# A change to a kernel

A Trainium2 kernel in raw Bass. Each change is traced through the code before it is run; then its result is given, and at the end why.

## The inputs

From the reference program:

~~~python
D_MODEL = 1024
BATCH = 1
SEQ = 512
DEPTH = 2
HGRN_HEADS = 4
HGRN_DK = D_MODEL // (2 * HGRN_HEADS)
HGRN_DV = D_MODEL // (2 * HGRN_HEADS)
RET_HEADS = 4
RET_DK = D_MODEL // (2 * RET_HEADS)
RET_DV = D_MODEL // (2 * RET_HEADS)
LIN_CHUNK = 64
EVEN_COLS = [HGRN_HEADS * HGRN_DK, HGRN_HEADS * HGRN_DK, HGRN_HEADS * HGRN_DV, HGRN_HEADS * HGRN_DV,
             RET_HEADS * RET_DK, RET_HEADS * RET_DK, RET_HEADS * RET_DV, RET_HEADS * RET_DV]
EVEN_MIX_OUT = HGRN_HEADS * HGRN_DV + RET_HEADS * RET_DV
NSA_HD = 64
NSA_HEADS = D_MODEL // NSA_HD
NSA_KV_GROUPS = 2
CMP_BLOCK = 32
CMP_STRIDE = 16
SLC_BLOCK = 64
SLC_TOPN = 16
WINDOW = 512
Q_BLOCK = 128
KVW = NSA_KV_GROUPS * NSA_HD
ODD_COLS = [NSA_HEADS * NSA_HD, KVW, KVW, KVW, KVW, KVW, KVW, 3 * NSA_HEADS]
FFN_HIDDEN = ((8 * D_MODEL // 3 + 255) // 256) * 256
N_EVEN = (DEPTH + 1) // 2
N_ODD = DEPTH // 2
RMS_EPS = 1e-6
NEG_INF = -1e30
FORCE_SCORE = 1e9
GRID_W = 64
CTX_LEN = 256
HEAD_DIM = 64
def setup_inputs(seed=0):
    out = dict(first_inputs(seed))
    for name, value in second_inputs(seed + 1).items():
        if name != "x":
            out[name + "_2"] = value
    return out
def setup_inputs(seed=0):
    import zlib
    import numpy as np
    out = dict(_drawn_inputs(seed))
    spreads = {}
    factors = {'ffn_norm': 2.9,
     'final_norm': 2.957,
     'hgrn_lower_bounds': 8.0,
     'hgrn_out_norm': 5.912,
     'ret_out_norm': 5.916,
     'cmp_pos_k': 64.0,
     'ctx_2': 4.413,
     'ada_b_2': 2.771,
     'diff_lambda_2': 8.0,
     'diff_subln_g_2': 64.0,
     'q_norm_g_2': 39.863,
     'k_norm_g_2': 34.915,
     'conv_b_2': 23.494,
     'cmp_pos_v': 7.491,
     'cmp_w1_k': 4.456,
     'cmp_w2_k': 4.784}
    for name, (base, spread) in spreads.items():
        noise = np.random.default_rng([zlib.crc32(name.encode()), seed]).standard_normal(out[name].shape)
        drawn = base * np.exp(spread * noise) if base else spread * noise
        out[name] = __import__('jax').numpy.asarray(drawn.astype(out[name].dtype))
    for name, factor in factors.items():
        out[name] = (out[name] * factor).astype(out[name].dtype)
    return out
~~~

## The kernel

This version passes the check below. Parts that the changes do not touch are left out, as marked.

~~~python
from contextlib import ExitStack
import numpy as np
import concourse.bass as bass
from concourse import mybir
F32 = mybir.dt.float32
F32R = mybir.dt.float32r
U32 = mybir.dt.uint32
ACT = mybir.ActivationFunctionType
ALU = mybir.AluOpType
AX = mybir.AxisListType
P = 128
T = 512
TT = T // P
# ... lines 14 to 16 left out
NK = CTX + T
# ... lines 18 to 21 left out
NC = T // CMP_STRIDE - CMP_BLOCK // CMP_STRIDE + 1
# ... lines 23 to 48 left out
def with_ada(name, first=0):
# ... lines 50 to 67 left out
NCP = 32
SLOPES = [2.0 ** (-8.0 * (h + 1) / NSA_HEADS) for h in range(NSA_HEADS)]
def counts_before(step):
    at, before = 0, {}
    for name, _ in PLAN:
        before[name] = at
# ... lines 74 to 77 left out
G_BEFORE = counts_before(lambda n: 8 if n in ("ret_in", "nsa_in", "attn_in", "conv_in") else 0)
NSA_JOBS = 8 * TT * 2
ATT_JOBS = 32
ROPE_TILES = [("aq", m) for m in range(4)] + [("ak", m) for m in range(4)] + [("bk", 0)] + [("bq", m) for m in range(4)]
# ... lines 82 to 89 left out
def program(nc, dram, out):
    with ExitStack() as ctx:
        def sem(name):
            return ctx.enter_context(nc.semaphore(name))
# ... lines 94 to 114 left out
        g_hi, g_lo = sb("g_hi", [P, KT, T], F32R), sb("g_lo", [P, KT, T], F32R)
# ... lines 116 to 126 left out
        banks = ctx.enter_context(nc.psum_tensor("banks", [P, 8, T], F32))
        psum = [banks[:, b, :] for b in range(8)]
        def table(name, rows=P, cols=P):
            return tab[0:rows, TAB[name]:TAB[name] + cols]
        ident, ones, half_ones, rot = (table(n) for n in ("ident", "ones", "half_ones", "rot"))
        eps = table("eps", cols=1)
        def v(name, k=0, rows=P):
            return vec[0:rows, VEC[name] + k:VEC[name] + k + 1]
        norm_items = [("sq", [P, KT, T]), ("s2", [P, T]), ("diag", [P, TT, P]),
                      ("r", [P, TT]), ("y", [P, KT, T])]
# ... lines 137 to 139 left out
        A = overlay("hgrn_", [("q", [P, 4, T]), ("k", [P, 4, T]), ("cum", [P, 4, T]), ("d", [P, 4, T]),
# ... lines 141 to 144 left out
        A["osq"], A["rstd"] = A["d"][:, 0, :], A["d"][:, 1, :]
        R = overlay("ret_", [("q", [P, 4, T]), ("k", [P, 4, T]), ("vt", [P, 4, T]), ("v", [P, 4, T]),
                             ("gate", [P, 4, T]), ("gamma", [P, 4, T]), ("attn", [P, 2, 1280]),
                             ("o", [P, 2, T]), ("osq", [P, T]), ("rstd", [P, T])])
        low_items = [("q", [P, 8, T]), ("ks", [P, 2, T]), ("kw", [P, 2, T]), ("raw", [P, 4, T]), ("vs", [P, TT, P]),
                     ("vw", [P, TT, P]), ("flat", [P, 2, CMP_BLOCK, NC]), ("pc", [P, 2, 8, NCP]), ("kc", [P, 2, NCP]),
# ... lines 151 to 156 stand in the diff
        S1 = overlay("nsa1_", [("w1", [P, 2, CMP_BLOCK, P]), ("w2", [P, 2, P]), ("pos", [P, 2, CMP_BLOCK]),
                               ("glw", [P, KT, 48]), ("tab", [P, T + 4 * NCP + 16 * 4 * NCP])], NSA_HIGH)
        S2 = overlay("nsa2_", [("s", [P, 3, 2, T]), ("pt", [P, 2, 2, T]), ("pct", [P, TT, 4, P])], NSA_HIGH)
        dist = S1["tab"][:, 0:T]
        cvalid = S1["tab"][:, T:T + 4 * NCP].rearrange("p (q c) -> p q c", q=TT)
        cbias = S1["tab"][:, T + 4 * NCP:].rearrange("p (q r m c) -> p q r m c", q=TT, r=2, m=8)
        keep = [("aq", [P, 4, T]), ("bq", [P, 4, T]), ("ak", [P, 4, NK]), ("bk", [P, 2, NK]),
                ("av", [P, KEY_TILES, T]), ("bv", [P, KEY_TILES, P]), ("ao", [P, 4, T]), ("lam", [P, 4]),
                ("nm", [P, 2, 2]), ("sum", [P, 2, 2]), ("r", [P, 2, 2])]
        B2 = overlay("attn_", keep)
        ATT_HIGH = sum(size_of(shape) for _, shape in keep)
# ... lines 168 to 174 stand in the diff
        w_hi_done, w_lo_done = sem("w_hi_done"), sem("w_lo_done")
        unit_done = sem("unit_done")
        bank_free = [sem(f"bank_free{s}") for s in range(2)]
        tab_in, x_in = sem("tab_in"), [sem(f"x_in{q}") for q in range(4)]
        mask_in, gamma_in = sem("mask_in"), sem("gamma_in")
        out_done = sem("out_done")
        dve_step, act_step = sem("dve_step"), sem("act_step")
        c_silu, c_hi, c_ready = sem("c_silu"), sem("c_hi"), sem("c_ready")
        ada_loaded, ada_done, ada_taken = sem("ada_loaded"), sem("ada_done"), sem("ada_taken")
        ada_added, ctx_added, ada_step, ctx_step = (sem(n) for n in ("ada_added", "ctx_added", "ada_step", "ctx_step"))
        acc_done = sem("acc_done")
        s1_done, s2_done = sem("s1_done"), sem("s2_done")
        rope_c, rope_ln, bk_copied = sem("rope_c"), sem("rope_ln"), sem("bk_copied")
        var_done, diag_done, scale_done, pool_step = (sem(n) for n in ("var_done", "diag_done", "scale_done",
                                                                      "pool_step"))
        sq_done, stat_done = sem("sq_done"), sem("stat_done")
        y_done, y_hi, h_ready = sem("y_done"), sem("y_hi"), sem("h_ready")
        hid_done, hid_hi, g_ready = sem("hid_done"), sem("hid_hi"), sem("g_ready")
        hg_act, hg_v, hg_f, hg_log, hg_cum = sem("hg_act"), sem("hg_v"), sem("hg_f"), sem("hg_log"), sem("hg_cum")
        lb_m, lb_e, tr_done, tr_copied = sem("lb_m"), sem("lb_e"), sem("tr_done"), sem("tr_copied")
        lv_d, lv_e, lv_x, lv_gram, lv_kept = (sem(n) for n in ("lv_d", "lv_e", "lv_x", "lv_gram", "lv_kept"))
        o_sum, o_sq, o_stat, o_done, o_hi = (sem(n) for n in ("o_sum", "o_sq", "o_stat", "o_done", "o_hi"))
        root_done, o_root = sem("root_done"), sem("o_root")
        nsa_in, att_in, ctx_in, ctx_h = sem("nsa_in"), sem("att_in"), sem("ctx_in"), sem("ctx_h")
        vt_done, vt_copied, gl_done, gl_ready = sem("vt_done"), sem("vt_copied"), sem("gl_done"), sem("gl_ready")
        flat_done, cmp_sum, cmp_act, cmp_out, cmp_kept = (sem(n) for n in ("flat_done", "cmp_sum", "cmp_act",
                                                                          "cmp_out", "cmp_kept"))
        c_s, c_sub, c_exp, c_p, c_turned, c_kept = (sem(n) for n in ("c_s", "c_sub", "c_exp", "c_p", "c_turned",
                                                                    "c_kept"))
        n_s, n_max, n_exp, n_p, n_t, n_tk, n_o = (sem(n) for n in ("n_s", "n_max", "n_exp", "n_p", "n_t", "n_tk",
                                                                  "n_o"))
        n_hi = sem("n_hi")
        a_s, a_max, a_exp, a_p, a_t, a_tk, a_o, a_hi = (sem(n) for n in ("a_s", "a_max", "a_exp", "a_p", "a_t",
                                                                        "a_tk", "a_o", "a_hi"))
        shift_done, mean_done, xc_done, x_new = sem("shift_done"), sem("mean_done"), sem("xc_done"), sem("x_new")
# ... lines 210 to 216 stand in the diff
        aux = sb_aux
        def rope_raw(kind, m):
            return {"aq": B2["aq"][:, m, :], "ak": B2["ak"][:, m, :], "bq": B2["bq"][:, m, :],
                    "bk": B3["bkt"][:]}[kind]
        def modcol(part, k, who=0):
# ... lines 222 to 247 left out
        def _(pool):
            steps = [0]
            def landed(ins):
                ins.then_inc(pool_step, 1)
                steps[0] += 1
                pool.wait_ge(pool_step, steps[0])
# ... lines 254 to 326 left out
            for n, (kind, m) in enumerate(ROPE_TILES):
                raw = rope_raw(kind, m)
# ... lines 329 to 341 left out
        def _(act):
            steps = [0]
            def landed(ins):
                ins.then_inc(act_step, 1)
                steps[0] += 1
                act.wait_ge(act_step, steps[0])
# ... lines 348 to 371 left out
            def pairs(name, body, first=0, count=None):
                p0 = PAIR0[name] + first
                p1 = PAIR0[name] + PAIRS[name] if count is None else p0 + count
                if p0 == 0:
# ... lines 376 to 380 left out
                    p0 = 1
# ... lines 382 to 425 left out
            def head_norm(n):
                bank = psum[6 + n % 2]
                B = A if n < 4 else R
# ... lines 429 to 496 left out
            pairs("nsa_in", nothing, first=4)
            act.wait_ge(gl_done, 1)
            act.activation(S["gates"][:], psum[2][:, 0:TT * 48].rearrange("p (q n) -> p q n", q=TT), ACT.Sigmoid)\
               .then_inc(gl_ready, 1)
# ... lines 501 to 509 stand in the diff
                    act.wait_ge(n_max, j + 1)
                    if j > 1:
                        act.wait_ge(n_p, 2 * j - 2)
                    for b in range(2):
                        s2 = S2["s"][:, j % 3, b, 0:W]
                        act.activation(s2, s2, ACT.Exp, bias=S["nm"][:, j % 2, b:b + 1],
                                       accum_out=S["sum"][:, j % 2, b:b + 1]).then_inc(n_exp, 1)
                if j > 1:
                    i = j - 2
                    W = P * ((i // 2) % TT + 1)
                    for b in range(2):
# ... lines 521 to 523 left out
                        act.activation(S2["pt"][:, i % 2, b, 0:W], psum[6 + b][:, 0:W], ACT.Copy).then_inc(n_tk, 1)
                    if i % 8 == 1 and i > 8:
                        m = i // 8 - 1
                        act.wait_ge(n_o, 8 * (m + 1))
                        act.activation(g_hi[:, m, :], psum[m % 2], ACT.Copy).then_inc(n_hi, 1)
            act.wait_ge(n_o, NSA_JOBS)
            act.activation(g_hi[:, 7, :], psum[1], ACT.Copy).then_inc(n_hi, 1)
# ... lines 531 to 535 left out
            def settle(k, bias, scale):
                act.activation(x[:, k, :], N["y"][:, k, :], ACT.Identity, scale=scale, bias=bias).then_inc(x_new, 1)
            def norm_mod(r, bias):
# ... lines 539 to 541 left out
                if r < 8:
                    for k in range(KT):
                        act.wait_ge(y_done, KT * r + k + 1)
                        scale, shift = modulation(r, k)
# ... lines 546 to 556 left out
            def rope_steps():
                act.wait_ge(vt_copied, 7)
                for u in range(5):
                    raw = rope_raw(*ROPE_TILES[8 + u])
# ... lines 561 to 572 left out
                for g in range(2):
                    for half in range(2):
                        act.activation(B2["bk"][64 * half:64 * half + 64, g, :], B3["bkt"][64 * g:64 * g + 64, :],
                                       ACT.Copy).then_inc(bk_copied, 1)
            pairs("attn_in", nothing)
            act.wait_ge(lam_sum, 1)
            act.activation(B2["lam"][:, 0:2], psum[2][:, 0:2], ACT.Exp).then_inc(lam_exp, 1)
            rope_steps()
            for j in range(ATT_JOBS + 2):
                if j < ATT_JOBS:
# ... lines 583 to 586 left out
                    for b in range(2):
                        act.wait_ge(a_max, 2 * j + b + 1)
                        src = banks[:, 2 + 2 * b:4 + 2 * b, :].rearrange("p a t -> p (a t)")[:, 0:NK]
                        act.activation(B4["e"][:, j % 3, b, :], src, ACT.Exp, bias=B2["nm"][:, j % 2, b:b + 1],
                                       accum_out=B2["sum"][:, j % 2, b:b + 1]).then_inc(a_exp, 1)
                if j > 1:
                    for t in TURNS[j - 2]:
# ... lines 594 to 596 left out
                        act.activation(B4["pt"][:, t % 2, :], turned, ACT.Copy).then_inc(a_tk, 1)
                        if O_READY_AT.get(t) is not None:
                            u, last = O_READY_AT[t]
                            act.wait_ge(a_o, last + 1)
                            dst = B2["ao"][:, u, :] if u < 4 else g_hi[:, u, :]
                            act.activation(dst, psum[u % 2], ACT.Copy).then_inc(a_hi, 1)
# ... lines 603 to 613 stand in the diff
            def mlp(layer):
                for g in range(4):
                    name = f"mlp{layer}_up{g}"
                    def hidden(i, s, m, base=HIDDEN_BEFORE[name]):
                        act.wait_ge(unit_done, 2 * i + s + 1)
                        act.activation(F["act"][:, s, :], psum[s], ACT.Relu).then_inc(bank_free[s], 1)
                        act.wait_ge(hid_done, base + m + 1)
                        act.activation(g_hi[:, bass.ds(m, 1), :], row(F["hid"][:, s, :]), ACT.Copy).then_inc(hid_hi, 1)
# ... lines 622 to 631 left out
            def take_c(i, s, m):
                if s == 0:
                    act.wait_ge(unit_done, 2 * i + 1)
                    act.activation(C["c"][:], psum[0], ACT.Copy).then_inc(bank_free[0], 1)
                else:
                    act.wait_ge(bank_free[1], i + 1)
            def gated(i, s, m):
                k = m - 16
                act.wait_ge(hid_done, HIDDEN_BEFORE["conv_in"] + k + 1)
                act.activation(g_hi[:, bass.ds(k, 1), :], row(C["hid"][:, s, :]), ACT.Copy).then_inc(hid_hi, 1)
# ... lines 642 to 648 left out
        def _(dve):
            steps = [0]
            def landed(ins):
                ins.then_inc(dve_step, 1)
                steps[0] += 1
                dve.wait_ge(dve_step, steps[0])
# ... lines 655 to 670 left out
            def pairs(name, body, first=0, count=None):
                p0 = PAIR0[name] + first
                p1 = PAIR0[name] + PAIRS[name] if count is None else p0 + count
                if p0 == 0:
# ... lines 675 to 678 left out
                    p0 = 1
# ... lines 680 to 719 left out
            def head_norm(n):
                bank = psum[6 + n % 2]
                B = A if n < 4 else R
# ... lines 723 to 793 left out
            def exponents(e):
                B = 1 << (e - 1)
                c0, c1 = halves(A["cum"], B)
# ... lines 797 to 823 left out
            for e in range(0, 11):
# ... lines 825 to 845 left out
                if 1 <= e < 10:
                    X = A["x0"] if e % 2 else A["x1"]
                    dve.wait_ge(lv_e, e)
                    B = 1 << (e - 1)
# ... lines 850 to 904 left out
            p0 = PAIR0["nsa_in"]
            slots = {0: 0, 1: 1, 3: 2, 5: 3}
            for u in range(6):
# ... lines 908 to 910 left out
                if u in slots:
                    dve.tensor_copy(S["raw"][:, slots[u], :], psum[s]).then_inc(bank_free[s], 1)
# ... lines 913 to 915 left out
            dve.wait_ge(bank_free[1], p0 + 7)
            for b in range(2):
                for a in range(2):
# ... lines 919 to 921 left out
                    dve.tensor_tensor(S["flat"][:, b, 16 * a:16 * a + 16, :], src, pos, ALU.add).then_inc(flat_done, 1)
# ... lines 923 to 925 left out
            for b in range(2):
                dve.wait_ge(vt_done, b + 1)
                dve.tensor_copy(S["vs" if b == 0 else "vw"][:], psum[6 + b].rearrange("p (q n) -> p q n", q=TT))\
# ... lines 929 to 934 left out
            dve.wait_ge(cmp_out, 2)
            out_v = psum[4][:, 0:NC].rearrange("p (o n) -> p o n", o=1).broadcast_to([P, 4, NC])
            dve.tensor_copy(S["vrep"][:, :, 0:NC], out_v).then_inc(cmp_kept, 1)
            dve.wait_ge(cmp_out, 3)
            for j in range(4):
# ... lines 940 to 967 stand in the diff
            for j in range(NSA_JOBS + 1):
                if j < NSA_JOBS:
                    m, qi, half = j // 8, (j // 2) % TT, j % 2
                    h, W = 2 * m + half, P * (qi + 1)
                    dve.wait_ge(n_s, j + 1)
# ... lines 973 to 975 left out
                    s2 = S2["s"][:, j % 3, :, 0:W]
                    sums = banks[:, 2 + 2 * (j % 2):4 + 2 * (j % 2), 0:W]
                    landed(dve.scalar_tensor_tensor(s2, far, -SLOPES[h], sums, ALU.mult, ALU.add))
                    dve.tensor_reduce(S["nm"][:, j % 2, :], s2, AX.X, ALU.max, negate=True).then_inc(n_max, 1)
                if j:
                    i = j - 1
                    m, qi, half = i // 8, (i // 2) % TT, i % 2
# ... lines 983 to 985 left out
                    landed(dve.reciprocal(r, S["sum"][:, i % 2, :]))
# ... lines 987 to 1060 left out
            for n in range(5):
                dve.wait_ge(vt_done, 2 + n + 1)
                bank = banks[:, 4 + 2 * (n % 2):6 + 2 * (n % 2), :].rearrange("p b t -> p (b t)")[:, 0:NK]
                bank = bank.rearrange("p (k n) -> p k n", n=P)
# ... lines 1065 to 1067 left out
            lc = B2["lam"]
# ... lines 1069 to 1073 left out
            def norm_rows(u):
                raw = rope_raw(*ROPE_TILES[8 + u])
# ... lines 1076 to 1078 left out
            for n, (kind, m) in enumerate(ROPE_TILES):
                if n >= 7 and n < 12:
                    norm_rows(n - 7)
                raw = rope_raw(kind, m)
# ... lines 1083 to 1087 left out
                dve.tensor_tensor(raw[:, w - T:w], sine, rope_cos[:, n % 2, :], ALU.add).then_inc(rope_done, 1)
            def low_out2(u):
                dve.wait_ge(a_hi, u + 1)
                dve.tensor_tensor(g_lo[:, u, :], psum[u % 2], g_hi[:, u, :].bitcast(F32), ALU.subtract)\
                   .then_inc(g_ready, 1)
            for j in range(ATT_JOBS + 1):
                if j < ATT_JOBS:
                    if j > 1:
                        dve.wait_ge(a_exp, 2 * j - 2)
                    for b in range(2):
                        dve.wait_ge(a_s, 2 * j + b + 1)
                        sums = banks[:, 2 + 2 * b:4 + 2 * b, :].rearrange("p a t -> p (a t)")[:, 0:NK]
                        dve.tensor_reduce(B2["nm"][:, j % 2, b:b + 1], sums, AX.X, ALU.max, negate=True)\
                           .then_inc(a_max, 1)
                if j:
                    i = j - 1
                    dve.wait_ge(a_exp, 2 * i + 2)
                    e, r = B4["e"][:, i % 3], B2["r"][:, i % 2, :]
                    landed(dve.reciprocal(r, B2["sum"][:, i % 2, :]))
                    if i < 16:
                        landed(dve.tensor_scalar(r[:, 1:2], r[:, 1:2], lc[:, 3:4], None, ALU.mult))
# ... lines 1109 to 1111 left out
                        dve.scalar_tensor_tensor(B4["comb"][:, i % 2, :], e[:, 0, :], r[:, 0:1], e[:, 1, :],
                                                 ALU.mult, ALU.add).then_inc(a_p, 1)
                    else:
                        for b in range(2):
                            dve.tensor_scalar(e[:, b, :], e[:, b, :], r[:, b:b + 1], None, ALU.mult).then_inc(a_p, 1)
# ... lines 1117 to 1130 stand in the diff
                    xm = x[:, bass.ds(m, 1), :]
                    dve.scalar_tensor_tensor(xm, row(psum[s]), mod[:, bass.ds(8 * part + m, 1), 0], xm,
                                             ALU.mult, ALU.add).then_inc(bank_free[s], 1)
                    if r:
                        dve.wait_ge(bank_free[s], i + 1)
                        dve.wait_ge(shift_done, r - 4)
                        dve.scalar_tensor_tensor(N["xc"][:, bass.ds(m, 1), :], row(psum[3]), -1.0 / P, xm,
                                                 ALU.mult, ALU.add).then_inc(xc_done, 1)
# ... lines 1139 to 1142 left out
            def mlp(layer):
                for g in range(4):
                    name = f"mlp{layer}_up{g}"
                    def hidden(i, s, m, base=HIDDEN_BEFORE[name]):
# ... lines 1147 to 1150 left out
                        dve.tensor_tensor(g_lo[:, bass.ds(m, 1), :], row(F["hid"][:, s, :]),
                                          g_hi[:, bass.ds(m, 1), :].bitcast(F32), ALU.subtract).then_inc(hid_lo, 1)
# ... lines 1153 to 1197 left out
        def _(pe):
            def unit(i, s, moving, kts=KT, fresh=None):
                pe.wait_ge(w_lo_done, 2 * i + s + 1)
                if not isinstance(i, int) or i > 0:
                    pe.wait_ge(bank_free[s], i)
                for bank, hi, lo in moving:
                    for n, k in enumerate(fresh[2][:kts] if fresh else range(kts)):
                        if fresh:
                            pe.wait_ge(fresh[0], fresh[1] + n + 1)
                        for a, (w, m) in enumerate(((w_hi, hi), (w_hi, lo), (w_lo, hi))):
                            mm = pe.matmul(bank, w[s][:, k, :], m[:, k, :], start=(n == 0 and a == 0),
                                           stop=(n == kts - 1 and a == 2))
                mm.then_inc(unit_done, 1)
            def ada_unit(name, i, first):
                if with_ada(name, first):
                    a = i - ada_skipped(name)
                    pe.wait_ge(ada_added, a + 1)
                    if not isinstance(a, int) or a > 0:
                        pe.wait_ge(ada_taken, a)
                    if PAIR0[name] < ADA_BOTH:
                        pe.matmul(psum[3][:, 1:2], ada_sum[:, 1, :], ones[:, 0:1], start=True, stop=True)
                    pe.matmul(psum[3][:, 0:1], ada_sum[:, 0, :], ones[:, 0:1], start=True, stop=True)\
                        .then_inc(ada_done, 1)
            IN_ORDER = tuple(range(KT))
            def pairs(name, hi, lo, kts=KT, first=0, count=None, fresh=None, r=None):
                p0 = PAIR0[name] + first
# ... lines 1224 to 1239 stand in the diff
                        mm = pe.matmul(psum[2][:, first + t:first + t + 1], acc[:, t * P:(t + 1) * P], ones[:, 0:1],
                                       start=True, stop=True)
                    return mm
                if r > 4:
                    pe.wait_ge(s1_done, r - 4)
                    token_sums(N["s1"], TT)
                    pe.matmul(psum[4], ones, N["s1"][:], start=True, stop=True).then_inc(mean_done, 1)
# ... lines 1247 to 1249 left out
                pe.matmul(psum[2], ones, N["diag"][:].rearrange("p t n -> p (t n)"), start=True, stop=True)\
                    .then_inc(scale_done, 1)
            def turn(B, name, n0, ready):
                pe.wait_ge(ada_taken, ready + 4)
                for h in range(4):
                    pe.wait_ge(bank_free[h % 2], ready + h // 2 + 1)
                    for t in range(TT):
                        mm = pe.transpose(psum[2 + h][:, t * P:(t + 1) * P], B[name][:, h, t * P:(t + 1) * P], ident)
                    mm.then_inc(tr_done, 1)
            def stat(n):
                B = A if n < 4 else R
# ... lines 1261 to 1263 left out
                pe.matmul(psum[4 + n % 2], ones, B["osq"][:], start=True, stop=True).then_inc(o_stat, 1)
# ... lines 1265 to 1268 left out
            for e in range(10):
# ... lines 1270 to 1274 left out
                for h in range(4):
# ... lines 1276 to 1278 left out
                    X = A["x0"] if e % 2 else A["x1"]
# ... lines 1280 to 1282 left out
                    if e < 8:
                        for t in range(TT):
                            mm = pe.matmul(grams[:, cols(t)], left[:, h, cols(t)], right[:, h, cols(t)],
                                           start=True, stop=True)
                    elif e == 8:
                        for t in (0, 2):
                            mm = pe.matmul(grams[:, cols(t // 2)], X[:, h, cols(t)], X[:, h, cols(t + 1)],
                                           start=True, stop=True)
                    else:
                        for t in (0, 1):
                            mm = pe.matmul(grams[:, cols(2 * t, 2)], X[:, h, cols(t)], X[:, h, cols(2, 2)],
# ... lines 1294 to 1296 left out
            for n in range(4):
# ... lines 1298 to 1300 left out
                for it in range(TT):
                    for jt in range(it + 1):
                        mm = pe.matmul(psum[6 + n % 2][:, it * P:(it + 1) * P], A["v"][:, n, jt * P:(jt + 1) * P],
# ... lines 1304 to 1309 left out
            for n in range(4):
# ... lines 1311 to 1319 left out
                for jt in range(TT):
                    pe.wait_ge(ret_a, 4 * n + jt + 1)
                    w = T - P * jt
                    mm = pe.matmul(psum[6 + n % 2][:, jt * P:T], R["v"][:, n, jt * P:(jt + 1) * P],
# ... lines 1324 to 1339 left out
            for qi in range(TT):
                for k in range(KT):
                    for a, part in enumerate((h_hi, h_lo)):
                        mm = pe.matmul(psum[2][:, 48 * qi:48 * qi + 48], part[:, k, qi * P:(qi + 1) * P].bitcast(F32),
                                       S1["glw"][:, k, :], start=(k == 0 and a == 0), stop=(k == KT - 1 and a == 1))
            mm.then_inc(gl_done, 1)
            p0 = PAIR0["nsa_in"]
            pe.wait_ge(bank_free[1], p0 + 7)
            for b in range(2):
                for t in range(TT):
                    mm = pe.transpose(psum[6 + b][:, t * P:(t + 1) * P], S["raw"][:, 2 + b, t * P:(t + 1) * P], ident)
                mm.then_inc(vt_done, 1)
            for b in range(2):
                pe.wait_ge(flat_done, 2 * b + 2)
                for k in range(CMP_BLOCK):
                    mm = pe.matmul(psum[4 + b][:, 0:NC], S1["w1"][:, b, k, :], S["flat"][:, b, k, :],
                                   start=(k == 0), stop=(k == CMP_BLOCK - 1))
                mm.then_inc(cmp_sum, 1)
            pe.wait_ge(ada_taken, PAIR0["nsa_in"] + 4)
            for b in range(2):
                pe.wait_ge(cmp_act, 2)
                pe.matmul(psum[3 + b][:, 0:NC], S1["w2"][:, b, :], S["hid"][:, b, 0:NC],
                          start=True, stop=True).then_inc(cmp_out, 1)
            pe.wait_ge(cmp_kept, 1)
            pe.transpose(psum[5][:, 0:P], S["vrep"][:].rearrange("p j c -> p (j c)"), ident).then_inc(cmp_out, 1)
# ... lines 1365 to 1383 stand in the diff
            pe.wait_ge(c_kept, TT)
            for j in range(NSA_JOBS + 3):
                if j < NSA_JOBS:
                    m, qi, half = j // 8, (j // 2) % TT, j % 2
                    rows = slice(64 * half, 64 * half + 64)
                    if j > 1:
                        pe.wait_ge(n_max, j - 1)
                    for b, keys in enumerate((S["ks"], S["kw"])):
                        mm = pe.matmul(banks[:, 2 + 2 * (j % 2) + b, 0:P * (qi + 1)], S["q"][rows, m, qi * P:(qi + 1) * P],
                                       keys[rows, m // 4, 0:P * (qi + 1)], start=True, stop=True)
                    mm.then_inc(n_s, 1)
                if 2 <= j < NSA_JOBS + 2:
                    i = j - 2
                    qi = (i // 2) % TT
                    for b in range(2):
# ... lines 1399 to 1401 left out
                        for t in range(qi + 1):
                            mm = pe.transpose(psum[6 + b][:, t * P:(t + 1) * P], S2["s"][:, i % 3, b, t * P:(t + 1) * P],
                                              ident)
                        mm.then_inc(n_t, 1)
                if j >= 3:
# ... lines 1407 to 1409 left out
                    if i % 8 == 0 and m >= 2:
                        pe.wait_ge(g_ready, G_BEFORE["nsa_in"] + m - 1)
# ... lines 1412 to 1415 left out
                    for b, values in enumerate((S["vs"], S["vw"])):
                        for t in range(qi + 1):
                            mm = pe.matmul(o, values[:, t, 64 * g:64 * g + 64], S2["pt"][:, i % 2, b, t * P:(t + 1) * P],
# ... lines 1419 to 1431 left out
            p0 = PAIR0["attn_in"]
# ... lines 1433 to 1440 left out
            for n in range(5):
# ... lines 1442 to 1446 left out
                bank = banks[:, 4 + 2 * (n % 2):6 + 2 * (n % 2), :].rearrange("p b t -> p (b t)")
                src = B3["avt"][:, n, :] if n < 4 else B3["bvt"][:]
                for t in range(KEY_TILES):
                    mm = pe.transpose(bank[:, t * P:(t + 1) * P], src[:, t * P:(t + 1) * P], ident)
# ... lines 1451 to 1455 left out
            def square_sums(u):
# ... lines 1457 to 1459 left out
                for c0 in range(0, w, T):
                    mm = pe.matmul(rope_sums(u)[:, c0:min(c0 + T, w)], half_ones, squares[:, c0:min(c0 + T, w)],
                                   start=True, stop=True)
                mm.then_inc(rope_st, 1)
            for n, (kind, m) in enumerate(ROPE_TILES):
                raw = rope_raw(kind, m)
# ... lines 1466 to 1475 left out
            def turn_lot(j, t):
# ... lines 1477 to 1481 left out
                for k in range(KEY_TILES):
                    mm = pe.transpose(turned[:, k * P:(k + 1) * P], src[:, k * P:(k + 1) * P], ident)
                mm.then_inc(a_t, 1)
            def add_lot(t):
# ... lines 1486 to 1500 left out
                for k in range(KEY_TILES):
                    mm = pe.matmul(o, values[:, k, :], B4["pt"][:, t % 2, k * P:(k + 1) * P], start=(k == 0),
                                   stop=(k == KEY_TILES - 1))
                mm.then_inc(a_o, 1)
            for j in range(ATT_JOBS + 2):
                if j < ATT_JOBS:
                    qi = j % 4
                    m = j // 4 if j < 16 else (j - 16) // 4
                    for b in range(2):
                        if j:
                            pe.wait_ge(a_exp, 2 * j + b - 1)
                        rows = slice(64 * b, 64 * b + 64)
                        q = B2["aq" if j < 16 else "bq"][rows, m, qi * P:(qi + 1) * P]
                        keys = B2["ak"][rows, m, :] if j < 16 else B2["bk"][rows, m // 2, :]
                        for a, (c0, c1) in enumerate(((0, T), (T, NK))):
                            mm = pe.matmul(banks[:, 2 + 2 * b + a, 0:c1 - c0], q, keys[:, c0:c1], start=True, stop=True)
                        mm.then_inc(a_s, 1)
                if j > 1:
                    for t in TURNS[j - 2]:
                        turn_lot(j - 2, t)
                        if t:
                            add_lot(t - 1)
# ... lines 1523 to 1529 stand in the diff
                    pairs(f"mlp{layer}_up{g}", h_hi, h_lo,
                          fresh=(h_ready, KT * (6 + 2 * layer - 1), IN_ORDER) if g == 0 else None)
                    pairs(f"mlp{layer}_down{g}", g_hi, g_lo, fresh=(hid_lo, 8 * (4 * layer + g), IN_ORDER),
                          r=6 + 2 * layer if g == 3 else None)
            norm(5)
# ... lines 1535 to 1537 left out
            pairs("out3", g_hi, g_lo, fresh=(g_ready, G_BEFORE["conv_in"], IN_ORDER), r=7)
# ... lines 1539 to 1573 left out
    u["attn_in"], u["out2"] = tiles(w["attn_w_in_2"][0]), tiles(w["attn_w_out_2"][0])
# ... lines 1575 to 1604 left out
def shape_tables():
# ... lines 1606 to 1628 left out
    bias = np.where(ok[:, :, None, None, :], -slopes[None, None, :, :, None] * far_c[:, :, None, None, :], -1e30)
# ... lines 1630 to 1651 left out
~~~

## The check

Each version is built for the chip and then run in the instruction-level simulator with its race detector on. The run must end, and the outputs must be finite and agree with the reference within bounds. A version can fail by a data race, a semaphore race, a deadlock, NaN or inf, wrong values, a read of memory that it has not written, or a refusal by the build. The simulator fills memory that was never written with NaN and refuses most reads of bytes that still belong to an earlier tile. The race detector takes semaphore waits and drains, with what follows from them, as order. Queue order serves between TensorE's matmuls and transposes, except in the row-tile case below; on another engine it does not order a compute instruction's write after an earlier compute instruction's read, whatever the distance. It also counts as data races, when nothing orders them, two engines on one PSUM bank and 32-partition quadrant, reads included; two matmuls from different row tiles of one tiling mode into one bank and quadrant; and two Pool instructions in which different Q7 cores both read or both write the same 16 partitions, the cores being counted from each operand's start partition. A wait on an engine's compute instruction covers its earlier compute instructions. Most reads of SBUF or PSUM bytes last written under another tensor's name are refused, padding included.

## Change 1, to the kernel above

~~~diff
--- before.py
+++ after.py
@@ -151,6 +151,7 @@
                      ("vz", [P, 4, P]), ("gates", [P, TT, 48]),
                      ("cm", [P, 2, 8]), ("cr", [P, 2, 8]), ("nm", [P, 2, 2]), ("sum", [P, 2, 2]), ("r", [P, 2, 2])]
         S = overlay("nsa_", low_items)
+        probs = [S["pc"], S["raw"][:, 0, :].rearrange("p (r m c) -> p r m c", r=2, m=8)]
         early = S["pc"][:].rearrange("p r m c -> p (r m) c")
         S["vrep"], S["hid"] = early[:, 0:4, :], early[:, 4:6, :]
         NSA_HIGH = max(sum(size_of(shape) for _, shape in low_items), sum(size_of(shape) for _, shape in norm_items))
@@ -168,7 +169,8 @@
         B3 = overlay("attn1_", [("ctx", [P, KT, CTX]), ("avt", [P, 4, NK]), ("bvt", [P, NK]), ("bkt", [P, NK]),
                                 ("rope", [P, 2, T]), ("sq", [P, NK]), ("rstd", [P, NK])], ATT_HIGH)
         B4 = overlay("attn2_", [("e", [P, 3, 2, NK]), ("comb", [P, 2, NK]), ("pt", [P, 2, NK])], ATT_HIGH)
-        B4["osq"], B4["rstd"], B4["o"] = B4["e"][:, 0, 0, 0:T], B4["e"][:, 0, 1, 0:T], B4["comb"][:, :, 0:T]
+        spare = B4["e"][:].rearrange("p n b t -> p (n b t)")[:, 0:8 * T].rearrange("p (n t) -> p n t", t=T)
+        B4["osq"], B4["rstd"], B4["o"] = spare[:, 0:4, :], spare[:, 4:8, :], B4["comb"][:, :, 0:T]
         C = overlay("conv_", [("u", [P, T + 2]), ("c", [P, T]), ("y", [P, KT, T]), ("hid", [P, 2, T])])
         cosines, sines = B3["rope"][:, 0, :], B3["rope"][:, 1, :]
         w_loaded = [sem(f"w_loaded{s}") for s in range(2)]
@@ -210,7 +212,7 @@
         rope_rot, rope_sq, rope_st, rope_root, rope_n, rope_done = (sem(n) for n in (
             "rope_rot", "rope_sq", "rope_st", "rope_root", "rope_n", "rope_done"))
         lam_prod, lam_sum, lam_exp, u_done = sem("lam_prod"), sem("lam_sum"), sem("lam_exp"), sem("u_done")
-        f_sq, f_stat, f_root, f_o, f_hi = (sem(n) for n in ("f_sq", "f_stat", "f_root", "f_o", "f_hi"))
+        f_sq, f_stat, f_ln, f_root, f_o, f_hi = (sem(n) for n in ("f_sq", "f_stat", "f_ln", "f_root", "f_o", "f_hi"))
         ret_in, ret_s, ret_a = sem("ret_in"), sem("ret_s"), sem("ret_a")
         h_mod, hid_lo, aux_done = sem("h_mod"), sem("hid_lo"), sem("aux_done")
         turned = banks[:, 6:8, :].rearrange("p b t -> p (b t)")[:, 0:NK]
@@ -501,9 +503,14 @@
             for b in range(2):
                 act.wait_ge(cmp_sum, b + 1)
                 act.activation(S["hid"][:, b, 0:NC], psum[4 + b][:, 0:NC], ACT.Silu).then_inc(cmp_act, 1)
-            for qi in range(TT):
-                act.wait_ge(c_sub, qi + 1)
-                act.activation(S["pc"][:], S["pc"][:], ACT.Exp).then_inc(c_exp, 1)
+            for qi in range(TT + 1):
+                if qi < TT:
+                    act.wait_ge(c_sub, qi + 1)
+                    act.activation(probs[qi % 2][:], probs[qi % 2][:], ACT.Exp).then_inc(c_exp, 1)
+                if qi:
+                    act.wait_ge(c_turned, qi)
+                    act.activation(S2["pct"][:, qi - 1], psum[7].rearrange("p (g n) -> p g n", g=4), ACT.Copy)\
+                       .then_inc(c_kept, 1)
             for j in range(NSA_JOBS + 2):
                 if j < NSA_JOBS:
                     qi, W = (j // 2) % TT, P * ((j // 2) % TT + 1)
@@ -603,11 +610,14 @@
             act.wait_ge(a_o, N_TURNS)
             act.activation(g_hi[:, 7, :], psum[1], ACT.Copy).then_inc(a_hi, 1)
             for h in range(4):
-                if h:
-                    act.wait_ge(f_stat, h)
-                act.activation(B4["osq"][:], B2["ao"][:, h, :], ACT.Square).then_inc(f_sq, 1)
+                act.activation(B4["osq"][:, h, :], B2["ao"][:, h, :], ACT.Square).then_inc(f_sq, 1)
+            for h in range(4):
                 act.wait_ge(f_stat, h + 1)
-                act.activation(B4["rstd"][:], psum[2 + h], ACT.Sqrt, bias=eps, scale=1.0 / P).then_inc(f_root, 1)
+                act.activation(B4["rstd"][:, h, :], psum[2 + h], ACT.Ln, bias=eps, scale=1.0 / P).then_inc(f_ln, 1)
+            act.wait_ge(f_ln, 4)
+            for h in range(4):
+                act.activation(B4["rstd"][:, h, :], B4["rstd"][:, h, :], ACT.Exp, scale=-0.5).then_inc(f_root, 1)
+            for h in range(4):
                 act.wait_ge(f_o, h + 1)
                 act.activation(g_hi[:, h, :], B4["o"][:, h % 2, :], ACT.Copy).then_inc(f_hi, 1)
             last_product("out2", 5)
@@ -940,28 +950,34 @@
                 ins = dve.tensor_copy(S["vz"][32 * j:32 * j + 32, j, :], psum[5][32 * j:32 * j + 32, 0:P])
             ins.then_inc(cmp_kept, 1)
             dve.wait_ge(gl_ready, 1)
-            for qi in range(TT):
+            def shifted_scores(qi):
+                pc = probs[qi % 2]
                 dve.wait_ge(c_s, qi + 1)
-                if qi:
-                    dve.wait_ge(c_turned, qi)
+                if qi > 1:
+                    dve.wait_ge(c_turned, qi - 1)
                 for par in range(2):
-                    landed(dve.tensor_tensor(S["pc"][:, par], psum[2 + par][:, 0:256].rearrange(
+                    landed(dve.tensor_tensor(pc[:, par], psum[2 + 2 * (qi % 2) + par][:, 0:256].rearrange(
                         "p (m c) -> p m c", m=8), cbias[:, qi, par], ALU.add))
-                landed(dve.tensor_reduce(S["cm"][:], S["pc"][:], AX.X, ALU.max))
+                landed(dve.tensor_reduce(S["cm"][:], pc[:], AX.X, ALU.max))
                 cm = S["cm"][:].rearrange("p r (m o) -> p r m o", o=1).broadcast_to([P, 2, 8, NCP])
-                dve.tensor_tensor(S["pc"][:], S["pc"][:], cm, ALU.subtract).then_inc(c_sub, 1)
+                dve.tensor_tensor(pc[:], pc[:], cm, ALU.subtract).then_inc(c_sub, 1)
+            def gated_probs(qi):
+                pc = probs[qi % 2]
                 dve.wait_ge(c_exp, qi + 1)
-                landed(dve.tensor_reduce(S["cr"][:], S["pc"][:], AX.X, ALU.add))
+                landed(dve.tensor_reduce(S["cr"][:], pc[:], AX.X, ALU.add))
                 landed(dve.reciprocal(S["cr"][:], S["cr"][:]))
                 gate = S["gates"][:, qi, :].rearrange("p (m r c) -> p r m c", r=2, c=3)[:, :, :, 0]
                 landed(dve.tensor_tensor(S["cr"][:], S["cr"][:], gate, ALU.mult))
                 cr = S["cr"][:].rearrange("p r (m o) -> p r m o", o=1).broadcast_to([P, 2, 8, NCP])
-                landed(dve.tensor_tensor(S["pc"][:], S["pc"][:], cr, ALU.mult))
+                landed(dve.tensor_tensor(pc[:], pc[:], cr, ALU.mult))
                 valid = cvalid[:, qi, :].rearrange("p (o c) -> p o c", o=1).broadcast_to([P, 16, NCP])
-                pc = S["pc"][:].rearrange("p r m c -> p (r m) c")
-                dve.tensor_tensor(pc, pc, valid, ALU.mult).then_inc(c_p, 1)
-                dve.wait_ge(c_turned, qi + 1)
-                dve.tensor_copy(S2["pct"][:, qi], psum[7].rearrange("p (g n) -> p g n", g=4)).then_inc(c_kept, 1)
+                flat_pc = pc[:].rearrange("p r m c -> p (r m) c")
+                dve.tensor_tensor(flat_pc, flat_pc, valid, ALU.mult).then_inc(c_p, 1)
+            for qi in range(TT + 1):
+                if qi < TT:
+                    shifted_scores(qi)
+                if qi:
+                    gated_probs(qi - 1)
             def low_out(m, ready, bank):
                 dve.wait_ge(ready, m + 1)
                 dve.tensor_tensor(g_lo[:, m, :], bank, g_hi[:, m, :].bitcast(F32), ALU.subtract).then_inc(g_ready, 1)
@@ -1117,14 +1133,17 @@
                         if i in (22, 26, 30):
                             low_out2(4 + (i - 22) // 4)
             low_out2(7)
-            for h in range(4):
-                dve.wait_ge(f_root, h + 1)
-                landed(dve.reciprocal(B4["rstd"][:], B4["rstd"][:]))
-                o = B4["o"][:, h % 2, :]
-                dve.scalar_tensor_tensor(o, B2["ao"][:, h, :], lc[:, 2:3], B4["rstd"][:], ALU.mult, ALU.mult)\
-                   .then_inc(f_o, 1)
-                dve.wait_ge(f_hi, h + 1)
-                dve.tensor_tensor(g_lo[:, h, :], o, g_hi[:, h, :].bitcast(F32), ALU.subtract).then_inc(g_ready, 1)
+            for h in range(5):
+                if h < 4:
+                    if h > 1:
+                        dve.wait_ge(g_ready, G_BEFORE["attn_in"] + 4 + h - 1)
+                    dve.wait_ge(f_root, h + 1)
+                    dve.scalar_tensor_tensor(B4["o"][:, h % 2, :], B2["ao"][:, h, :], lc[:, 2:3], B4["rstd"][:, h, :],
+                                             ALU.mult, ALU.mult).then_inc(f_o, 1)
+                if h:
+                    dve.wait_ge(f_hi, h)
+                    dve.tensor_tensor(g_lo[:, h - 1, :], B4["o"][:, (h - 1) % 2, :], g_hi[:, h - 1, :].bitcast(F32),
+                                      ALU.subtract).then_inc(g_ready, 1)
             def gated_residual(name, part, r=None):
                 def body(i, s, m):
                     dve.wait_ge(unit_done, 2 * i + s + 1)
@@ -1224,16 +1243,16 @@
                 p1 = PAIR0[name] + PAIRS[name] if count is None else p0 + count
                 if fresh:
                     unit(p0, 0, [(psum[0], hi, lo)], kts, fresh)
-                    ada_unit(name, p0, first)
                     if r:
                         pe.wait_ge(bank_free[0], p0 + 1)
                         pe.matmul(psum[3], ones, x[:, 0, :], start=True, stop=True).then_inc(shift_done, 1)
                     unit(p0, 1, [(psum[1], hi, lo)], kts)
+                    ada_unit(name, p0, first)
                     p0 += 1
                 with pe.Fori(p0, p1) as i:
                     unit(i, 0, [(psum[0], hi, lo)], kts)
+                    unit(i, 1, [(psum[1], hi, lo)], kts)
                     ada_unit(name, i, first)
-                    unit(i, 1, [(psum[1], hi, lo)], kts)
             def norm(r):
                 def token_sums(acc, first):
                     for t in range(TT):
@@ -1365,19 +1384,24 @@
             pe.wait_ge(vt_copied, 2)
             pe.wait_ge(cmp_kept, 2)
             pe.wait_ge(gl_ready, 1)
-            for qi in range(TT):
-                if qi:
-                    pe.wait_ge(c_sub, qi)
+            def compressed_scores(qi):
+                if qi > 1:
+                    pe.wait_ge(c_sub, qi - 1)
                 for par in range(2):
                     rows = slice(64 * par, 64 * par + 64)
                     for m in range(8):
-                        mm = pe.matmul(psum[2 + par][:, NCP * m:NCP * m + NCP], S["q"][rows, m, qi * P:(qi + 1) * P],
+                        bank = psum[2 + 2 * (qi % 2) + par]
+                        mm = pe.matmul(bank[:, NCP * m:NCP * m + NCP], S["q"][rows, m, qi * P:(qi + 1) * P],
                                        S["kc"][rows, m // 4, :], start=True, stop=True)
                 mm.then_inc(c_s, 1)
+            compressed_scores(0)
+            for qi in range(TT):
+                if qi + 1 < TT:
+                    compressed_scores(qi + 1)
                 pe.wait_ge(c_p, qi + 1)
                 if qi:
                     pe.wait_ge(c_kept, qi)
-                pc = S["pc"][:].rearrange("p r m c -> p (r m c)")
+                pc = probs[qi % 2][:].rearrange("p r m c -> p (r m c)")
                 for g in range(4):
                     mm = pe.transpose(psum[7][:, g * P:(g + 1) * P], pc[:, g * P:(g + 1) * P], ident)
                 mm.then_inc(c_turned, 1)
@@ -1523,7 +1547,7 @@
             add_lot(N_TURNS - 1)
             for h in range(4):
                 pe.wait_ge(f_sq, h + 1)
-                pe.matmul(psum[2 + h], ones, B4["osq"][:], start=True, stop=True).then_inc(f_stat, 1)
+                pe.matmul(psum[2 + h], ones, B4["osq"][:, h, :], start=True, stop=True).then_inc(f_stat, 1)
             pairs("out2", g_hi, g_lo, fresh=(g_ready, G_BEFORE["attn_in"], (4, 5, 6, 7, 0, 1, 2, 3)), r=5)
             def mlp(layer):
                 for g in range(4):
~~~

### Trace

1. The hunks in order.
 - `probs`: `S["pc"]`, plus `S["raw"][:, 0, :]` viewed as [2, 8, 32].
 - `spare`: `osq` and `rstd` become four slots each inside `e`.
 - New semaphore `f_ln`.
 - ACT: the compressed Exp alternates over `probs`, and the `pct` copy moves here from DVE.
 - ACT tail: four Squares, four Ln, a wait, four Exp, four copies.
 - DVE: compressed softmax split into `shifted_scores` and `gated_probs`.
 - DVE tail: pipelined by one, no reciprocal.
 - PE `pairs`: `ada_unit` (bank 3) moves behind `unit(.., 1, ..)`.
 - PE: compressed scores alternate banks 2,3 and 4,5, one ahead.
 - PE: `f_stat` reads `osq[:, h, :]`.

2. Shapes. 2·8·32 = 512 = T, so the `raw` view is exact. `e` has 3·2·768 = 4608 words and `spare` takes 4096, contiguous. Both are views of their own tensors, so names do not change. One semaphore is added; no space grows.

3. Is `raw` slot 0 still read when DVE writes `probs[1]` at qi = 1? Its readers are the `flat` additions. PE waits `flat_done, 2 * b + 2`, up to 4, then increments `cmp_sum`; ACT gives `cmp_act`; PE waits `cmp_act, 2` and gives `cmp_out`; DVE runs `dve.wait_ge(cmp_out, 2)`. That chain orders the reads before the write. Transposes of `raw` use slots 2 and 3. `probs[0]` overlays `vrep` and `hid`, whose PE reads precede the matmul counted by `c_s` = 1.

4. Banks 4 and 5 for scores of qi = 1. Earlier they held `cmp_sum`, the `cmp_out` product (bank 4) and the `vrep` transpose (bank 5). ACT's Silu reads are covered by `cmp_act, 2`. DVE's reads for `vrep` and `vz` are covered by `pe.wait_ge(cmp_kept, 2)`. Bank 2's gates are covered by `gl_ready`. The two row halves write different banks within each round, and a bank keeps its half on reuse.

5. Reuse in the loop. Scores qi = 2 into banks 2,3 wait `c_sub, 1`; DVE's `landed` additions reading them precede that increment. qi = 3 waits `c_sub, 2` for banks 4,5. DVE's qi = 2 write of `probs[0]` waits `c_turned, 1`, which is transpose 0, following c_p 1 and c_exp 1. qi = 3 waits `c_turned, 2`. Buffers close.

6. Does `S["cm"]` get rewritten while the unwaited subtraction still reads it? At qi = 1 two `landed` additions come first; their `dve_step` wait covers the earlier subtraction. `cr` is read by a `landed` multiply in each round before the next reduce. Both close.

7. Deadlock by hand.
 - PE: scores 0, scores 1, wait c_p 1.
 - DVE: shifted 0, shifted 1, gated 0 (needs c_exp 1, from c_sub 1), giving c_p 1.
 - PE: transpose 0, scores 2 (c_sub 1), wait c_p 2, c_kept 1.
 - ACT: exp 0, exp 1 (c_sub 2), copy 0 (c_turned 1), giving c_kept 1.
 - DVE: shifted 2 (c_s 3, c_turned 1), gated 1, giving c_p 2.
 - PE: transpose 1, scores 3 (c_sub 2), wait c_p 3.
 - ACT: exp 2, copy 1. DVE: shifted 3 (c_turned 2), gated 2.
 - Last: PE transpose 3 after c_p 4 and c_kept 3; ACT's trip 4 copies it, and `pe.wait_ge(c_kept, TT)` is met.

 No cycle.

8. `pct` is now written by ACT from bank 7, legal for that engine. It lies at words 5120 to 7168 of the high area, inside `w1` (8192 words); PE's reads of `w1` end before `c_turned`. `tab` lies above. Bank 7 is rewritten only after `c_kept, qi`. DVE's first write of `S2["s"]` follows `n_s` 1, behind `c_kept` 4.

9. Tail: is every slot of `e` free when the Squares write without waiting? ACT has waited for `a_o, N_TURNS` and, per lot, the transposes; these follow DVE's `a_p`. So all reads of `e` are over. The `ao` rows were written by ACT; rows 2 and 3 used banks 0 and 1, which units 4 and 5 reuse, so the final `a_o` wait carries them if PE waits `a_hi` for the bank; those lines are left out.

10. The removed interleaving dropped an order: formerly `f_sq` = 4 followed `f_o` 3, hence `low_out2(7)`. Now `f_sq` says nothing of DVE's `low_out2(7)`. Can PE's out2 unit write bank 0 while DVE's `low_out2(6)` reads it? The first fresh wait only asks one `g_ready`, that is u = 4. But `low_out2(6)` runs at i = 30, ahead of the `a_p` operations of i = 31; the transposes of job 31 need those, and a wait on them covers earlier DVE work. The exact `a_p` wait stands in left-out lines. Bank 1, read by `low_out2(7)`, is written by `unit(p0, 1)`, after unit 0 has waited all eight `g_ready` counts. Closed on what is printed.

11. Statistics in banks 2 to 5: `f_sq` 1 follows all ACT Exp reads, which followed DVE's `a_max` reads. Ln waits `f_stat, h + 1`; Exp waits `f_ln, 4`. exp(-0.5·ln(sum/128 + eps)) is the old reciprocal root, and the argument is positive. DVE waits `f_root, h + 1`.

12. DVE tail. `o[0]` is rewritten at h = 2 behind `g_ready` base + 5, the four `low_out2` plus low 0; h = 3 behind base + 6. ACT's reads of `o` are behind `f_hi`, waited one trip earlier: f_hi 1 at h = 1. At h = 1, f_o 2 needs only f_root. At h = 4 the last low waits `f_hi, 4`, fed by f_o 4. No cycle, and `g_ready` still rises in the order 4,5,6,7,0,1,2,3.

13. `ada_unit` behind unit 1. With r set, bank 3 holds the shift sum for the whole loop; an ada write there would already have destroyed it in the old `Fori`, so those names carry no ada. Later PE users of bank 3 wait for `ada_taken` (`turn`, and `nsa_in` before `psum[3 + b]`). Could `unit(i, 1)` depend on ada i? It waits `bank_free[1]` at i, from the previous pair, and `w_lo_done`. Which engine makes `w_lo`, and whether it takes ada first, is left out; nothing printed makes a cycle. Counts do not change.

14. Weighing: no fault is found. The riskiest new access is PE's write of bank 0 in out2 without the old `f_sq` to `f_o` chain; DVE's queue position before the last `a_p`, with `fresh` on `g_ready` for bank 1, closes it. What remains uncertain is the moved `ada_unit` against unseen lines. The forecast is a pass.

Verdict before the run: it passes the check (chance of passing: 77 in 100).

### Result

The version passed the check.

## Why change 1 passed

A near version failed with a data race:

~~~text
PsumBankConflict: PSUM bank conflict (core 0): DVE READ(banks) and the earlier PE WRITE(banks) both use PSUM bank 2, partitions 0-31, and nothing orders them: the earlier instruction is PE instruction #3388 and engine DVE is only synchronized with PE instructions through #3380.
Prior Instruction I-11312 :  PE Matmult out=[dt.float32@banks_set+1504:[[4096, 128], [1, 32]]] in=[dt.float32@nsa_kc_109_set+32:[[64, 64], [1, 32]], dt.float32@nsa_q_101_set+3712:[[4096, 64], [1, 128]]] start_tensor_calc=True stop_tensor_calc=True tile_size=(64, 128) tile_position=(0, 0) 
[cut]
~~~

From that version to this one:

~~~diff
--- before.py
+++ after.py
@@ -957,5 +957,5 @@
                     dve.wait_ge(c_turned, qi - 1)
                 for par in range(2):
-                    landed(dve.tensor_tensor(pc[:, par], psum[2 + par][:, 256 * (qi % 2):256 * (qi % 2) + 256].rearrange(
+                    landed(dve.tensor_tensor(pc[:, par], psum[2 + 2 * (qi % 2) + par][:, 0:256].rearrange(
                         "p (m c) -> p m c", m=8), cbias[:, qi, par], ALU.add))
                 landed(dve.tensor_reduce(S["cm"][:], pc[:], AX.X, ALU.max))
@@ -1391,6 +1391,6 @@
                     rows = slice(64 * par, 64 * par + 64)
                     for m in range(8):
-                        c0 = 256 * (qi % 2) + NCP * m
-                        mm = pe.matmul(psum[2 + par][:, c0:c0 + NCP], S["q"][rows, m, qi * P:(qi + 1) * P],
+                        bank = psum[2 + 2 * (qi % 2) + par]
+                        mm = pe.matmul(bank[:, NCP * m:NCP * m + NCP], S["q"][rows, m, qi * P:(qi + 1) * P],
                                        S["kc"][rows, m // 4, :], start=True, stop=True)
                 mm.then_inc(c_s, 1)
~~~

The likeliest breaking point is PE now running one round ahead with the compressed scores. `compressed_scores(1)` has no wait, so its matmuls can run while DVE still reads round 0. `psum[2 + 2 * (qi % 2) + par]` keeps them apart: round 0 uses banks 2 and 3, round 1 banks 4 and 5. Round 2 returns to banks 2 and 3 behind `pe.wait_ge(c_sub, qi - 1)`, i.e. `c_sub` 1, which follows DVE's landed additions.

The near version kept banks 2 and 3 for every round and alternated only 256-column halves. The named write decodes to that: offset 1504 is bank 2, column 480 (256 + 32·7), and q offset 3712 is m = 7, qi = 1. It is the eighth matmul of round 1, #3388; DVE was ordered only through #3380, eight earlier. The DVE read is likely the round 0 addition of par 0 behind `c_s` 1.

The deciding rule, in the check and the message, is per bank and partition quadrant, so disjoint columns do not help. The Trainium skill's PSUM page agrees for the chip: the collision raises an error even at disjoint columns. In the passing kernel before the change, PE waited `c_sub, qi` before each next round.

The trace in hindsight. Steps 4 and 5 decided it: step 4 placed round 1 in banks 4 and 5 and step 5 closed reuse with "Scores qi = 2 into banks 2,3 wait `c_sub, 1`". Step 14 named the out2 write of bank 0 as riskiest; the near run failed instead at the score banks, which the trace had closed. Steps 9 and 10 leaned on left-out waits (`a_hi`, `a_p`). Step 13 inferred from the old loop that names with `r` carry no ada, since the body of `with_ada` is left out. The pass settles for the simulator that these, and the moved `ada_unit`, raise no race or deadlock.

To carry over. When a change lets PE run a round ahead of a DVE reader, check that the two rounds lie in different PSUM banks (or quadrants), since separate columns of one bank still conflict, and that a wait guards the first reuse.
